# A change to a kernel

A Trainium2 kernel in Tile. Each change is traced through the code before it is run; then its result is given, and at the end why.

## The inputs

From the reference program:

~~~python
D_MODEL = 2048
BATCH = 1
SEQ = 1024
DEPTH = 1
N_GROUPS = 4
GROUP_W = D_MODEL // N_GROUPS
D_MIX = N_GROUPS * GROUP_W
N_IN_BLOCKS = 15
CONV_W = 3
HG_HEADS = 4
HG_DK = GROUP_W // HG_HEADS
HG_CHUNK = 64
F_FLOOR = 1e-30
DA_HEADS = 4
DA_DV = GROUP_W // DA_HEADS
DA_DQK = DA_DV // 2
Q_BLOCK = 128
MASK_VALUE = -1e30
SG_CHUNK = 128
SG_GROUPS = 4
SG_CH = GROUP_W // SG_GROUPS
PLE_DIM = 256
ALPHA = (2 * DEPTH) ** 0.25
BETA = (8 * DEPTH) ** -0.25
LN_EPS = 1e-5
RMS_EPS = 1e-6
kernel_name = "hybrid_parallel_groups_conv_hgrn2_diffattn_sgu"
_first_inputs = setup_inputs
_narrow_inputs = setup_inputs
~~~

The reference program's inputs, by name, type and shape:

~~~text
x: float32 [1, 1024, 2048]
p: float32 [1, 1, 1024, 256]
w_in: float32 [1, 2048, 7680]
conv_w: float32 [1, 3, 512]
hgrn_lb: float32 [1, 512]
hgrn_norm_g: float32 [1, 512]
diff_lambda: float32 [1, 4, 64]
diff_norm_g: float32 [1, 512]
sg_ln_g: float32 [1, 512]
sg_ln_b: float32 [1, 512]
sg_w: float32 [1, 4, 128, 128]
sg_b: float32 [1, 4, 128]
w_out: float32 [1, 2048, 2048]
ln_g: float32 [1, 2048]
ln_b: float32 [1, 2048]
w_pe: float32 [1, 256, 2048]
w_pg: float32 [1, 2048, 2048]
~~~

## The kernel

This version passes the check below. Parts that the changes do not touch are left out, as marked.

~~~python
import math
from contextlib import ExitStack
import concourse.bass as bass
import concourse.tile as tile
from concourse import mybir
from concourse._compat import with_exitstack
F32 = mybir.dt.float32
F32R = mybir.dt.float32r
U8 = mybir.dt.uint8
AF = mybir.ActivationFunctionType
ALU = mybir.AluOpType
AX = mybir.AxisListType
PSUM = bass.MemoryType.PSUM
P = 128
SEQ = 1024
D = 2048
H = 512
NK = D // P
# ... lines 19 to 23 left out
MASKED = -1e30
LN_EPS = 1e-5
RMS_EPS = 1e-6
QK_SCALE = 64 ** -0.5
LEVELS = (1, 2, 4, 8, 16, 32, 64)
MASKED_LEVELS = 5
A_B, A_C, A_X, B_Q, B_F, B_I, C_Q, C_K, C_V, D_U, D_V, G_A, G_B, G_C, G_D = range(15)
@with_exitstack
def trunk_kernel(
# ... lines 33 to 44 left out
    sg_wT: bass.AP,
    ln_rows: bass.AP,
    masks: bass.AP,
    tri: bass.AP,
    out: bass.AP,
):
    nc = tc.nc
    V, S, G, T = nc.vector, nc.scalar, nc.gpsimd, nc.tensor
    const = ctx.enter_context(tc.tile_pool(name="const", bufs=1))
# ... lines 54 to 60 stand in the diff
    y_dram = [tc.dram_tile([P, SEQ], F32, name=f"y_dram{k}") for k in range(NK)]
# ... lines 62 to 70 stand in the diff
    hg_g = lambda j: chan_sb[:, 16 + j : 17 + j]
    nhalf = const.tile([P, 8], F32, name="nhalf")
    V.memset(nhalf, -0.5)
    S.copy(nhalf[:, 0:1], nhalf[:, 1:2])
    idle = const.tile([P, P], mybir.dt.bfloat16, name="idle")
    V.memset(idle, 0.0)
    for r in range(46):
        ps_idle = mx.tile([P, P], F32, tag="mx", name="ps_idle")
        T.matmul(ps_idle, lhsT=idle, rhs=idle, start=True, stop=True)
    lbt = const.tile([P, 4, 4], F32, name="lbt")
    lb_max, lb_e, lb, one_lb = lbt[:, 0], lbt[:, 1], lbt[:, 2], lbt[:, 3]
    da_g = const.tile([P, 4], F32, name="da_g")
# ... lines 83 to 89 stand in the diff
        S.activation(lb_e, lb_e, AF.Exp)
        V.tensor_copy(one_lb, lb_e)
        V.reciprocal(one_lb, one_lb)
        V.tensor_tensor(lb_e, lb_e, one_lb, op=ALU.mult)
        V.tensor_copy(lb, lb_e)
# ... lines 95 to 103 stand in the diff
        V.tensor_tensor(lamp, lamw[:, 0::2, :], lamw[:, 1::2, :], op=ALU.mult)
        V.tensor_reduce(lamt[:, 0:2], lamp, axis=AX.X, op=ALU.add)
        S.activation(lamt[:, 2:4], lamt[:, 0:2], AF.Exp)
        V.tensor_tensor(lamt[:, 5:6], lamt[:, 3:4], lamt[:, 2:3], op=ALU.subtract)
        V.tensor_scalar_add(neg_lam, lamt[:, 5:6], -LAM_INIT)
    queue = []
    def step():
        while queue:
            if next(queue[0], queue) is not queue:
                return
            queue.pop(0)
    def drain():
        while queue:
            step()
    early = lambda: tc.high_priority(offset=4000)
    hs = lambda t, h: t[:, h * H : (h + 1) * H]
    ch = lambda t: t.rearrange("p (c t) -> p c t", t=P)
# ... lines 121 to 127 stand in the diff
    )
    sums_dram = {
# ... lines 130 to 144 stand in the diff
    t1_dram = [tc.dram_tile([P, SEQ], F32, name=f"t1_{g}") for g in range(NG)]
    nx_dram = {n: [tc.dram_tile([P, 2, H], F32, name=f"{n}_{q}") for q in range(4)] for n in ("N1", "N4")}
    def w_raw(g, r, c):
        t = rpool.tile([P, SEQ], F32, tag="raw", name=f"b{r}{c}_{g}")
        src = w_in[col(g, c), 2 * (r - 1) : 2 * r]
        nc.sync.dma_start(t.rearrange("p (q w) -> p q w", q=2), src.rearrange("q p w -> p q w"))
        return t
    def w_split(raw):
        hi = wpool.tile([P, SEQ], F32R, tag="wh", name="wh")
        lo = wpool.tile([P, SEQ], F32R, tag="wl", name="wl")
        split(raw, hi, lo)
        return hi, lo
    def products(ps, w, xc, start, stop, every=0):
        (wh, wl), (xh, xl) = w, xc
        for k in range(8):
            c = slice(k * P, (k + 1) * P)
            for i3, (w_, x_) in enumerate(((wh, xh), (wh, xl), (wl, xh))):
                T.matmul(
# ... lines 163 to 167 left out
                    skip_group_check=True,
# ... lines 169 to 175 left out
    with tc.tile_pool(name="first", bufs=1) as first:
        sm = lambda name: first.tile([P, 2, H], F32, tag="sm", bufs=4, name=name)
        def x_build(what):
            with early():
                hi, lo = ([act.tile([P, 4, H], F32R, tag="act", name=f"{what}{i}{g}") for g in range(2)] for i in "hl")
# ... lines 181 to 202 left out
        def w_sums(name, w_src, rows1, rows2, kk):
            src = lambda r, c: w_src[2 * c - 2 : 2 * c, (rows1, rows2)[r - 1][kk]].rearrange("n p w -> p n w")
            d = {t: sums_dram[name][t][kk] for t in ("t1", "t2", "t3", "t4")}
            b22, b12, b11 = (got(f"s{r}{c}", src(r, c)) for r, c in ((2, 2), (1, 2), (1, 1)))
            yield
            put(ALU.add, d["t3"], b22, b22, b12)
            put(ALU.add, d["t1"], b12, b12, b11)
            put(ALU.add, d["t2"], b11, b11, b22)
            b21 = got("s21", src(2, 1))
            yield
            put(ALU.add, d["t4"], b21, b21, b11)
        b, chain, evs = {}, {}, {}
        def first_w(what, g):
            with early():
                if what == "P1":
                    b[g] = {"11": w_raw(g, 1, 1)}
                    return w_split(b[g]["11"])
# ... lines 220 to 232 stand in the diff
                return w_split(b[g].pop("t3" if what == "P7" else "t4"))
        def first_product(what, g, w=None):
            w = w or first_w(what, g)
            if what == "P1":
                chain[g] = pp.tile([P, H], F32, tag="pp", name=f"a{g}")
            ps = chain[g]
            products(ps, w, xs[{"P1": "A11", "P6": "S2", "P7": "S3", "P4": "A22"}[what]], what == "P1", True)
            if what in ("P1", "P7"):
                evs[g] = epool.tile([P, 2, H], F32, tag="e", name=f"ev{g}")
            S.copy(evs[g][:, {"P1": 0, "P6": 1, "P7": 1, "P4": 0}[what], :], ps)
            if what in ("P6", "P4"):
                i = 0 if what == "P6" else 1
                nc.scalar.dma_start(stash[g][:, i : i + 3 : 2, :], evs[g])
        ax = lambda n, dt=F32R: first.tile([P, 4, H], dt, tag="ax", bufs=4, name=n)
# ... lines 247 to 295 left out
        queue.extend([x_sums(q) for q in range(4)] + [w_sums(*HALVES[0], kk) for kk in range(8)])
        for g in range(5, NG):
            first_product("P1", g)
            step()
            if g == NG - 1:
                x_build("N1")
            first_product("P7", g - 1)
            first_product("P6", g)
            if g == NG - 1:
                x_build("A12")
            first_product("P4", g - 1)
        first_product("P7", NG - 1)
# ... lines 308 to 319 stand in the diff
            return wt(("W", "x1")[turns[0] % 2])
        bank = lambda n: pp.tile([P, H], F32, tag="pp", name=n)
        def second_w(g, what):
            with early():
                if what == "t1":
                    t = rpool.tile([P, SEQ], F32, tag="raw", name=f"t1_{g}")
                    nc.sync.dma_start(t, t1_dram[g])
                else:
                    t = w_raw(g, 2, int(what))
                return w_split(t)
        es, pbs = {}, {}
        def second(g):
            if g < NG:
                with early():
                    es[g] = e = [epool.tile([P, SEQ], F32, tag="e", name=f"e{c}_{g}") for c in range(2)]
                    for c in (1, 0):
                        src = stash[g][:, 2 * c : 2 * c + 2, :]
# ... lines 337 to 340 left out
            if g > 0:
                pb, f = pbs.pop(g - 1), es.pop(g - 1)
                products(pb, second_w(g - 1, "2"), xs["N4"], False, True, 2)
                V.tensor_tensor(hs(f[1], 0), pb, hs(f[1], 0), op=ALU.subtract)
                done[g - 1](f)
            if g < NG:
                pc = bank(f"c{g}")
                products(pc, second_w(g, "1"), xs["A12"], True, True, 2)
                V.tensor_tensor(hs(e[0], 0), hs(e[0], 0), pc, op=ALU.add)
        h_dram = {(b, j): tc.dram_tile([P, SEQ], F32, name=f"h{b}_{j}") for b in (C_K, C_V, C_Q, B_F, B_I, B_Q, D_V, D_U) for j in range(4)}
        def keep(b, j, e):
            nc.sync.dma_start(h_dram[b, j], e)
        def back(b, j, t):
            nc.gpsimd.dma_start(t, h_dram[b, j])
            return t
        def transpose_to(dst, src):
            for b in range(2):
# ... lines 358 to 367 stand in the diff
            ss = small.tile([P, 8], F32, tag="ss", name="ss")
            V.tensor_reduce(ss, sq, axis=AX.X, op=ALU.add)
            V.tensor_scalar(ss, ss, 1.0 / P, RMS_EPS, op0=ALU.mult, op1=ALU.add)
            rstd = small.tile([P, 8], F32, tag="rstd", name="rstd")
            G.tensor_tensor(rstd, ss, nhalf, op=ALU.pow)
            V.tensor_tensor(o, o, rstd.unsqueeze(2).broadcast_to([P, 8, P]), op=ALU.mult)
        def finish(o, norm, gt, y, kb):
            gt, y = ch(gt), ch(y)
            for b in range(2):
                ps = mx.tile([P, 4, P], F32, tag="mx", name="yt")
                for c in range(4):
                    T.transpose(ps[:, c, :], o[:, 4 * b + c, :], ident)
                c4 = slice(4 * b, 4 * b + 4)
# ... lines 381 to 389 left out
        def chan_a(j, e):
            z, y = e
            V.tensor_tensor(z, z, y, op=ALU.mult)
            V.tensor_scalar_mul(y, z, conv_w(2, j))
            V.scalar_tensor_tensor(y[:, 1:], z[:, :-1], conv_w(1, j), y[:, 1:], op0=ALU.mult, op1=ALU.add)
            V.scalar_tensor_tensor(y[:, 2:], z[:, :-2], conv_w(0, j), y[:, 2:], op0=ALU.mult, op1=ALU.add)
            nc.sync.dma_start(ya_dram[j], y)
        def gate_a(j, e):
            y = epool.tile([P, SEQ], F32, tag="e", name=f"ya{j}")
            nc.sync.dma_start(y, ya_dram[j])
            V.tensor_tensor(y, y, e[0], op=ALU.mult)
            S.activation(e[1], e[1], AF.Silu)
            V.tensor_tensor(y, y, e[1], op=ALU.mult)
            nc.sync.dma_start(y_dram[j], y)
        def turned(t, e):
            transpose_to(ch(t), ch(e))
            return ch(t)
        def unit_b(j):
            k, f, qt, lw = wt("k1"), back(B_F, j, wt("l1")), back(B_Q, j, wt("q1")), wtE()
            iv = back(B_I, j, wtE())
            yield
# ... lines 411 to 417 stand in the diff
            S.activation(lw, lw, AF.Ln)
            S.activation(f, f, AF.Ln, scale=1.0 / SPLIT)
            V.tensor_tensor(f, f, lw, op=ALU.add)
            yield
            vtok = turned(wt("vt"), iv)
            yield
            yield from mix_b(j, k, f, qt, vtok)
        def mix_b(j, kt, lt, qt, vtok):
            at = ch(wt("a1"))
            G.memset(at, 0.0)
# ... lines 428 to 430 left out
                    psg = mx.tile([P, 8, m], F32, tag="mx", name="gram")
# ... lines 432 to 445 left out
                    psg = mx.tile([P, 4, P], F32, tag="mx", name="gram")
# ... lines 447 to 454 left out
            for li, m in enumerate(LEVELS):
# ... lines 456 to 459 left out
                if m == 1:
                    S.activation(sg(e)[:, :, 0, :], sg(lt)[:, :, 1, :], AF.Exp, scale=0.5)
                    S.activation(sg(e)[:, :, 1, :], sg(lt)[:, :, 1, :], AF.Exp, scale=-0.5)
                    rs, ls = wtV(), wtV()
                    V.tensor_tensor(sg(rs)[:, :, 0, :], sg(qt)[:, :, 0, :], sg(e)[:, :, 1, :], op=ALU.mult)
                    V.tensor_tensor(sg(rs)[:, :, 1, :], sg(qt)[:, :, 1, :], sg(e)[:, :, 0, :], op=ALU.mult)
                    V.tensor_tensor(ls, kt, e, op=ALU.mult)
                else:
                    V.tensor_tensor(sg(e)[:, :, 0, :], cl, sg(lt)[:, :, 0, :], op=ALU.subtract)
                    S.activation(sg(e)[:, :, 0, :], sg(e)[:, :, 0, :], AF.Exp)
                    S.activation(sg(e)[:, :, 1, :], sg(lt)[:, :, 1, :], AF.Exp)
                    ls = rs = wtV()
                    V.tensor_tensor(sg(ls)[:, :, 0, :], sg(kt)[:, :, 0, :], sg(e)[:, :, 0, :], op=ALU.mult)
                    V.tensor_tensor(sg(ls)[:, :, 1, :], sg(qt)[:, :, 1, :], sg(e)[:, :, 1, :], op=ALU.mult)
# ... lines 474 to 479 stand in the diff
            S.activation(e, e, AF.Exp)
            V.tensor_tensor(kt, kt, e, op=ALU.mult)
            S.activation(lt, lt, AF.Exp)
            V.tensor_tensor(qt, qt, lt, op=ALU.mult)
            yield
            yield
            ktok = ch(wtV())
            transpose_to(ktok, ch(kt))
            o = ch(wtE())
            yield
            state = None
            for b in range(2):
                psu = mx.tile([P, 4, P], F32, tag="mx", name="upd")
                for c in range(4 if b == 0 else 3):
                    T.matmul(psu[:, c, :], lhsT=ktok[:, 4 * b + c, :], rhs=vtok[:, 4 * b + c, :], start=True, stop=True)
                pso = mx.tile([P, 4, P], F32, tag="mx", name="hgo")
                for c in range(4):
                    cg = 4 * b + c
                    T.matmul(pso[:, c, :], lhsT=at[:, cg, :], rhs=vtok[:, cg, :], start=(c == 0), stop=False)
# ... lines 499 to 505 stand in the diff
                        V.scalar_tensor_tensor(
                            nxt, state, ch(lt)[:, cg, P - 1 : P], psu[:, c, :], op0=ALU.mult, op1=ALU.add
                        )
                    state = nxt
                    states.append(state)
                yield
                for c in range(4):
                    cg = 4 * b + c
                    if cg > 0:
                        T.matmul(pso[:, c, :], lhsT=ch(qt)[:, cg, :], rhs=states[c], start=False, stop=(c == 3))
                S.copy(o[:, 4 * b : 4 * b + 4, :], pso)
            gt = gate_back("v1", 4 + j)
            rms(o, wtV())
            for _ in range(8):
                yield
            finish(o, hg_g(j), gt, wt("o"), 4 + j)
        def unit_c(j):
            kraw, vraw, qraw = back(C_K, j, wt("o")), back(C_V, j, wtE()), back(C_Q, j, wtE())
            yield
            yield
            kh = [wt(t, dt=F32R) for t in ("l1", "q1")]
            kl = [wt(t, dt=F32R) for t in ("k1", "v1")]
            for mp in range(2):
                own = slice(64 * mp, 64 * mp + 64)
                oth = slice(64 - 64 * mp, 128 - 64 * mp)
                src, hi = kraw[own, :], kh[mp][own, :]
# ... lines 532 to 538 stand in the diff
            qs = [wt(t, dt=F32R) for t in ("a1", "x1")]
            for mp in range(2):
                own = slice(64 * mp, 64 * mp + 64)
                oth = slice(64 - 64 * mp, 128 - 64 * mp)
                src, hi = qraw[own, :], qs[mp][own, :]
                S.copy(hi, src)
                V.tensor_tensor(qs[mp][oth, :], src, hi.bitcast(F32), op=ALU.subtract)
            yield
            yield
            yield
            yield from mix_c(j, kh, kl, qs, vtok)
        def mix_c(j, kh, kl, qs, vtok):
            o = ch(wt("o"))
# ... lines 552 to 558 stand in the diff
                    for pi, (a, b) in enumerate(cuts):
                        psc = mx.tile([P, H], F32, tag="mx", name="sc")
                        tiles.append(psc)
                        lhs = qs[mp][:, i * P : (i + 1) * P]
                        T.matmul(psc[:, : b - a], lhsT=lhs, rhs=kh[mp][:, a:b], start=True, stop=False)
                        T.matmul(psc[:, : b - a], lhsT=lhs, rhs=kl[mp][:, a:b], start=False, stop=True)
                        if b == n:
                            dg = psc[:, b - a - P : b - a]
                            V.tensor_tensor(dg, dg, causal, op=ALU.add)
                        V.tensor_reduce(mxs[:, pi : pi + 1], psc[:, : b - a], axis=AX.X, op=ALU.max)
                    nm = small.tile([P, 1], F32, tag="nm", name="nm")
                    if len(cuts) == 1:
                        V.tensor_scalar_mul(nm, mxs[:, 0:1], -QK_SCALE)
# ... lines 572 to 590 stand in the diff
            def turn(i, a_t):
                at = ch(wtW())
                for b in range((i + 4) // 4):
                    kn = min(4, i + 1 - 4 * b)
# ... lines 595 to 604 stand in the diff
                for kb in range(i + 1):
                    T.matmul(pso, lhsT=at[:, kb, :], rhs=vtok[:, kb, :], start=(kb == 0), stop=(kb == i))
                S.activation(o[:, i, :], pso, AF.Copy, scale=rc[:, 0:1])
            last = None
            for i in range(NCH):
                a_t, rc = scores(i)
                yield
                if last is not None:
# ... lines 613 to 615 left out
                last = (i, turn(i, a_t), rc)
# ... lines 617 to 626 left out
        def values_d(j):
            if not vd:
                vd.extend(wt(t).rearrange("p (c w) -> p c w", c=2) for t in ("v1", "x1", "l1", "k1"))
            e = back(D_V, j, wtE())
            for _ in range(4):
                yield
            for b in range(2):
                ps = mx.tile([P, 4, P], F32, tag="mx", name="tr")
                for c in range(4):
                    T.transpose(ps[:, c, :], ch(e)[:, 4 * b + c, :], ident)
                for i in range(2):
                    S.copy(vd[2 * b + i][:, :, j * P : (j + 1) * P], ps[:, 2 * i : 2 * i + 2, :])
                yield
        def norm_d(ws_bias):
            rows = wt("q1")
            nc.gpsimd.dma_start(rows, sg_rows[0:1, 0 : 2 * H].broadcast_to([P, 2 * H]))
            ln_g, ln_b = rows[:, 0:H], rows[:, H:]
            brow = wt("vt")
            nc.gpsimd.dma_start(brow[:, 0:H], sg_rows[0:1, 2 * H :].broadcast_to([P, H]))
            nc.gpsimd.dma_start(brow[:, H:], sg_wT)
            bias = brow[:, 0:H].rearrange("p (g t) -> p g t", t=P)
            ws = brow[:, H:].rearrange("p (g t) -> p g t", t=P)
            V.tensor_tensor(ws, ws, tril_t.unsqueeze(1).broadcast_to([P, 4, P]), op=ALU.mult)
            ws_bias.extend((ws, bias))
            mv = small.tile([P, 8, 2], F32, tag="mv", name="mv", bufs=1)
            for c in range(8):
                st = small.tile([P, 6], F32, tag="st", name="st")
                V.bn_stats(st, vd[c // 2][:, c % 2, :])
                V.bn_aggr(mv[:, c, :], st)
            rstd = small.tile([P, 8], F32, tag="rstd", name="rstd")
            ve = small.tile([P, 8], F32, tag="ss", name="ve")
            V.tensor_scalar_add(ve, mv[:, :, 1], LN_EPS)
            G.tensor_tensor(rstd, ve, nhalf, op=ALU.pow)
            for c in range(8):
                t = vd[c // 2][:, c % 2, :]
                V.scalar_tensor_tensor(t, t, mv[:, c, 0:1], ln_g, op0=ALU.subtract, op1=ALU.mult)
                V.scalar_tensor_tensor(t, t, rstd[:, c : c + 1], ln_b, op0=ALU.mult, op1=ALU.add)
                yield
        def unit_d(j, ws_bias):
            ws, bias = ws_bias
# ... lines 667 to 671 left out
                ps = mx.tile([P, 4, P], F32, tag="mx", name="sv")
# ... lines 673 to 686 left out
        done, ws_bias = {}, []
        def kept(g, more=()):
            def end(e):
                for (b, j), t in zip(PAIRS[g], e):
                    if b in (G_B, G_C):
                        gate_out(j + 4 * (b == G_B), t)
                    else:
                        if b == D_V:
                            S.activation(t, t, AF.Gelu_apprx_tanh)
                        keep(b, j, t)
                queue.extend(more)
            return end
        def kept_d(j):
            def end(e):
                S.activation(e[0], e[0], AF.Gelu_apprx_tanh)
                S.activation(e[1], e[1], AF.Silu)
                V.tensor_tensor(e[0], e[0], e[1], op=ALU.mult)
# ... lines 704 to 823 stand in the diff
        def onto_z(m, n, ps):
            V.tensor_tensor(z[m][:, n, :], z[m][:, n, :], ps, op=ALU.add)
        def stats_of(ms, ns):
            for m in ms:
                for n in ns:
                    V.bn_stats(stats[m][:, n, :], z[m][:, n, :])
        def evict(ps, put):
            with first_of_all():
                for n, m in pairs:
                    if ps[n] is not None:
                        put(n, m, ps[n][m])
        def pg_sums():
            name, w_src, rows1, rows2 = HALVES[1]
            for kk in range(8):
                ta, tb = (tail.tile([P, 2, 2, H], F32, tag=t, name=f"{t}{kk}") for t in ("lg", "lb"))
                b = {"22": ta[:, 0], "12": ta[:, 1], "11": tb[:, 0], "21": tb[:, 1]}
                for rc, t in b.items():
                    r, c = int(rc[0]), int(rc[1])
                    src = w_src[2 * c - 2 : 2 * c, (rows1, rows2)[r - 1][kk]]
                    nc.gpsimd.dma_start(t, src.rearrange("n p w -> p n w"))
                yield
                yield
                yield
                for t, o, i in (("t3", "22", "12"), ("t1", "12", "11"), ("t2", "11", "22"), ("t4", "21", "11")):
# ... lines 848 to 855 stand in the diff
        evict(psa, lambda n, m, ps: into_z(m, n + 2, ps, ALU.subtract))
        product(ops2, "S3", "t3", psa, cont=True)
        evict(psa, lambda n, m, ps: into_z(4 + m, n + 2, ps, ALU.subtract))
        product(ops2, "A22", "t4", psa, cont=True)
# ... lines 860 to 872 stand in the diff
                mv = tail.tile([P, 2], F32, tag="lnmv", name="lnmv", bufs=8)
                V.bn_aggr(mv, stats[m])
                rstd = tail.tile([P, 2], F32, tag="lnr", name="lnr", bufs=8)
                V.tensor_scalar_add(rstd[:, 0:1], mv[:, 1:2], LN_EPS)
                G.tensor_tensor(rstd[:, 1:2], rstd[:, 0:1], nhalf[:, 0:1], op=ALU.pow)
                mvs.append((mv, rstd))
            for n in range(4):
                for m in range(4):
                    mv, rstd = mvs[m]
                    t = z[4 * h + m][:, n, :]
                    V.scalar_tensor_tensor(t, t, mv[:, 0:1], lg[:, n, :], op0=ALU.subtract, op1=ALU.mult)
                    V.scalar_tensor_tensor(t, t, rstd[:, 1:2], lbias[:, n, :], op0=ALU.mult, op1=ALU.add)
# ... lines 885 to 888 left out
        def turn(h, lag):
            for _ in range(lag):
                yield
            for n in range(4):
                xt[n, h] = act.tile([P, 4, H], F32, tag="act", name=f"xt{n}{h}")
                for m in range(4):
                    ps = mx.tile([P, 4, P], F32, tag="mx", name="xt")
# ... lines 896 to 903 left out
        drain()
# ... lines 905 to 911 left out
        drain()
        held = lambda name: [act.tile([P, 4, H], F32, tag="act", name=f"{name}{n}") for n in range(2)]
# ... lines 914 to 916 left out
        for n in range(2):
# ... lines 918 to 921 left out
            if n == 0:
                drain()
# ... lines 924 to 930 left out
        drain()
        psa = [banks(0), banks(1)]
# ... lines 933 to 950 left out
        def ends(n, sg, half):
            wr, wh, wl = raw_tile("pe"), raw_tile("peh", F32R), raw_tile("pel", F32R)
# ... lines 953 to 960 left out
                ps = mx.tile([P, H], F32, tag="mx", name="pse")
# ... lines 962 to 983 left out
        def n4_build(kk):
            if kk % 4 == 0:
                n4.append([act.tile([P, 4, H], F32R, tag="act", name=f"n4{len(n4)}{i}") for i in range(2)])
            split(ops3.a_comb("N4", kk), *(t[:, kk % 4 : kk % 4 + 2, :] for t in n4[-1]))
        n4_of = lambda kk: [t[:, kk % 4 : kk % 4 + 2, :] for t in n4[kk // 4]]
        for n in range(2):
            psc = [None, None]
            psc[n] = banks(0)
            more = lambda kk: n4_build(kk) if n == 1 and kk % 2 == 0 else step()
# ... lines 993 to 1001 left out
        drain()
def _layout(inputs):
# ... lines 1004 to 1007 left out
    tiles = lambda w: w.reshape(w.shape[0] // P, P, 4, H).transpose(2, 0, 1, 3)
    cols = lambda v: v.reshape(-1, 4, P).transpose(2, 0, 1).reshape(P, -1)
    i, t = np.arange(P)[:, None], np.arange(P)[None, :]
    masks = [((i // (2 * m) == t // (2 * m)) & (i % (2 * m) < m) & (t % (2 * m) >= m)) for m in LEVELS[:MASKED_LEVELS]]
    masks[0] = masks[0] | (i == t)
    tri = [i == t, np.where(t <= i, 0.0, MASKED), i <= t]
# ... lines 1014 to 1031 left out
def kernel(**inputs):
# ... lines 1033 to 1037 left out
    for name, a in _layout(inputs).items():
        a = _np.ascontiguousarray(a)
        arrays[f"in_{name}_dram"] = a
        args.append(
            nc.dram_tensor(f"in_{name}_dram", a.shape, mybir.dt.from_np(a.dtype), kind="ExternalInput").ap()
        )
    args.append(nc.dram_tensor("out_0_dram", (SEQ, D), F32, kind="ExternalOutput").ap())
# ... lines 1045 to 1048 left out
~~~

## The check

Each version is built for the chip and then run in the instruction-level simulator with its race detector on. The run must end, and the outputs must be finite and agree with the reference within bounds. A version can fail by a data race, a semaphore race, a deadlock, NaN or inf, wrong values, a read of memory that it has not written, or a refusal by the build. The simulator fills memory that was never written with NaN and refuses most reads of bytes that still belong to an earlier tile. Tile gives a tile its slot at its first write; tiles of one tag take their slots in the order in which the code first writes them, while other ready work may be reordered; a deadlock over slots is found when the kernel is built.

## Change 1, to the kernel above

~~~diff
--- before.py
+++ after.py
@@ -54,7 +54,7 @@
     small = ctx.enter_context(tc.tile_pool(name="small", bufs=4))
     act = ctx.enter_context(tc.tile_pool(name="act", bufs=12))
     wpool = ctx.enter_context(tc.tile_pool(name="wpool", bufs=2))
-    rpool = ctx.enter_context(tc.tile_pool(name="rpool", bufs=5))
+    rpool = ctx.enter_context(tc.tile_pool(name="rpool", bufs=6))
     epool = ctx.enter_context(tc.tile_pool(name="epool", bufs=5))
     pp = ctx.enter_context(tc.tile_pool(name="pp", bufs=4, space=PSUM))
     mx = ctx.enter_context(tc.tile_pool(name="mx", bufs=4, space=PSUM))
@@ -62,9 +62,7 @@
     ya_dram = [tc.dram_tile([P, SEQ], F32, name=f"ya_dram{k}") for k in range(4)]
     g_dram = [tc.dram_tile([P, SEQ], F32, name=f"g_dram{k}") for k in range(8)]
     xln_dram = [tc.dram_tile([P, D], F32, name=f"xln_dram{m}") for m in range(NCH)]
-    tri_sb = const.tile([P, 3, P], F32, name="tri_sb")
-    ident, causal, tril_t = tri_sb[:, 0, :], tri_sb[:, 1, :], tri_sb[:, 2, :]
-    masks_sb = const.tile([P, MASKED_LEVELS, P], U8, name="masks_sb")
+    ident = const.tile([P, P], F32, name="ident")
     chan_sb = const.tile([P, 24], F32, name="chan_sb")
     conv_w = lambda tap, j: chan_sb[:, 4 * tap + j : 4 * tap + j + 1]
     lb_raw = chan_sb[:, 12:16]
@@ -83,7 +81,7 @@
     lamt = const.tile([P, 8], F32, name="lamt")
     neg_lam = lamt[:, 4:5]
     def small_setup(pool):
-        nc.gpsimd.dma_start(tri_sb, tri)
+        nc.gpsimd.dma_start(ident, tri[:, 0, :])
         nc.gpsimd.dma_start(chan_sb, chan)
         V.tensor_copy(lb_max, lb_raw)
         V.tensor_tensor(lb_e, lb_raw, lb_max, op=ALU.subtract)
@@ -95,9 +93,6 @@
         V.tensor_tensor(lb, lb, lb_e, op=ALU.subtract)
         V.tensor_scalar(one_lb, lb, -1.0, 1.0, op0=ALU.mult, op1=ALU.add)
         V.tensor_scalar_mul(da_g, chan_sb[:, 20:24], 1.0 - LAM_INIT)
-        mask_in = pool.tile([P, MASKED_LEVELS, P], mybir.dt.int32, tag="sm", bufs=4, name="mask_in")
-        nc.gpsimd.dma_start(mask_in, masks)
-        V.tensor_copy(masks_sb, mask_in)
         lamw = pool.tile([P, 4, 64], F32, tag="sm", bufs=4, name="lamw")
         nc.gpsimd.dma_start(lamw, lam_in.broadcast_to([P, 4, 64]))
         lamp = pool.tile([P, 2, 64], F32, tag="sm", bufs=4, name="lamp")
@@ -121,7 +116,7 @@
     def split(raw, hi, lo):
         S.copy(hi, raw)
         V.tensor_tensor(lo, raw, hi.bitcast(F32), op=ALU.subtract)
-    YORD = (2, 1, 3, 0)
+    YORD = (2, 3, 0, 1)
     HALVES = (
         ("o", w_out, [4 * g + k for g in YORD[:2] for k in range(4)], [4 * g + k for g in YORD[2:] for k in range(4)]),
         ("g", w_pg, list(range(8)), list(range(8, 16))),
@@ -130,15 +125,12 @@
         name: {t: [tc.dram_tile([P, 2, H], F32, name=f"{name}{t}_{kk}") for kk in range(8)] for t in ("t1", "t2", "t3", "t4")}
         for name, *_ in HALVES
     }
-    PAIRS = []
-    for j in range(4):
-        PAIRS += [((C_K, j), (C_V, j)), ((C_Q, j), (G_C, j))]
-    for j in range(4):
-        PAIRS += [((B_F, j), (B_I, j)), ((B_Q, j), (G_B, j))]
-    PAIRS += [((D_V, 0), (D_V, 1)), ((D_V, 2), (D_V, 3))]
-    PAIRS += [((D_U, j), (G_D, j)) for j in range(4)]
-    for j in range(4):
-        PAIRS += [((A_C, j), (A_X, j)), ((A_B, j), (G_A, j))]
+    u_c = [[((C_K, j), (C_V, j)), ((C_Q, j), (G_C, j))] for j in range(4)]
+    u_b = [[((B_F, j), (B_I, j)), ((B_Q, j), (G_B, j))] for j in range(4)]
+    u_a = [[((A_C, j), (A_X, j)), ((A_B, j), (G_A, j))] for j in range(4)]
+    u_d = [((D_U, j), (G_D, j)) for j in range(4)]
+    PAIRS = [((D_V, 0), (D_V, 1)), ((D_V, 2), (D_V, 3))] + u_c[0] + u_d[:2] + u_c[1] + u_d[2:] + u_c[2]
+    PAIRS += u_a[0] + u_c[3] + u_a[1] + u_b[0] + u_b[1] + u_a[2] + u_b[2] + u_b[3] + u_a[3]
     NG = len(PAIRS)
     col = lambda g, c: 4 * PAIRS[g][c - 1][0] + PAIRS[g][c - 1][1]
     stash = [tc.dram_tile([P, 4, H], F32, name=f"stash{g}") for g in range(NG)]
@@ -220,13 +212,12 @@
                 if what == "P6":
                     if "11" not in b[g]:
                         b[g]["11"] = w_raw(g, 1, 1)
-                    b11, b12, b22 = b[g]["11"], w_raw(g, 1, 2), w_raw(g, 2, 2)
+                    b11, b12, b22, b21 = b[g]["11"], w_raw(g, 1, 2), w_raw(g, 2, 2), w_raw(g, 2, 1)
                     V.tensor_tensor(b22, b22, b12, op=ALU.add)
                     V.tensor_tensor(b12, b12, b11, op=ALU.add)
                     nc.scalar.dma_start(t1_dram[g], b12)
                     V.tensor_tensor(b11, b11, b22, op=ALU.add)
                     w = w_split(b11)
-                    b21 = w_raw(g, 2, 1)
                     V.tensor_tensor(b21, b21, b11, op=ALU.add)
                     b[g] = {"t3": b22, "t4": b21}
                     return w
@@ -308,12 +299,109 @@
         x_build("N4")
         first_product("P4", NG - 1)
         drain()
+    ys = {}
+    first_of_all = lambda: tc.high_priority(offset=8000)
+    raw_tile = lambda name, dt=F32: rpool.tile([P, 2, H], dt, tag="raw", name=name)
+    etile = lambda name, dt=F32: epool.tile([P, 2, H], dt, tag="e", name=name)
+    USES = {
+        "S2": ("11", "21", "22"), "S3": ("11", "21"), "N1": ("21", "22"), "N4": ("11", "12", "21", "22"),
+        **{f"A{rc}": (rc,) for rc in ("11", "12", "21", "22")},
+    }
+    class Operands:
+        def __init__(self, name, w_src, rows1, rows2, a):
+            self.name, self.w, self.rows, self.a = name, w_src, (rows1, rows2), a
+            self.dram = sums_dram[name]
+        def b(self, what, kk, n=None):
+            s = raw_tile(what)
+            if what[0] == "b":
+                r, c = int(what[1]), int(what[2])
+                k = self.rows[r - 1][kk]
+                if n is None:
+                    nc.sync.dma_start(s, self.w[2 * c - 2 : 2 * c, k].rearrange("n p w -> p n w"))
+                else:
+                    nc.sync.dma_start(s, self.w[2 * c - 2 + n, k : k + 2].rearrange("k p w -> p k w"))
+            else:
+                src = self.dram[what]
+                if n is None:
+                    nc.sync.dma_start(s, src[kk])
+                else:
+                    for i in range(2):
+                        nc.sync.dma_start(s[:, i, :], src[kk + i][:, n, :])
+            return s
+        def a_comb(self, what, kk):
+            a = {rc: self.a(int(rc[0]), int(rc[1]), kk) for rc in USES[what]}
+            if what[0] == "A":
+                src = a[what[1:]]
+            else:
+                src = etile("at")
+                if what == "S3":
+                    V.tensor_tensor(src, a["11"], a["21"], op=ALU.subtract)
+                else:
+                    V.tensor_tensor(src, a["21"], a["22"], op=ALU.subtract)
+                if what in ("S2", "N4"):
+                    V.tensor_tensor(src, src, a["11"], op=ALU.subtract)
+                if what == "N4":
+                    V.tensor_tensor(src, src, a["12"], op=ALU.add)
+            return src
+        def a_split(self, what, kk):
+            hi, lo = etile("ah", F32R), etile("al", F32R)
+            split(self.a_comb(what, kk), hi, lo)
+            return hi, lo
+        def b_split(self, raw):
+            hi = wpool.tile([P, 2, H], F32R, tag="wh", name="th")
+            lo = wpool.tile([P, 2, H], F32R, tag="wl", name="tl")
+            split(raw, hi, lo)
+            return hi, lo
+    def product(ops, a, b, ps, n=None, more=lambda kk: None, cont=False, a_kept=None):
+        for kk in range(8):
+            with early():
+                if n is None:
+                    wh, wl = ops.b_split(ops.b(b, kk))
+                elif kk % 2 == 0:
+                    wh, wl = ops.b_split(ops.b(b, kk, n))
+                if kk % 2 == 0:
+                    ah, al = ops.a_split(a, kk) if a_kept is None else a_kept(kk)
+            for nn in (0, 1) if n is None else (n,):
+                wi = nn if n is None else kk % 2
+                for m in range(4):
+                    t = slice(m * P, (m + 1) * P)
+                    for i3, (l, w) in enumerate(((ah, wh), (al, wh), (ah, wl))):
+                        T.matmul(
+                            ps[nn][m],
+                            lhsT=l[:, kk % 2, t],
+                            rhs=w[:, wi, :],
+                            start=(not cont and kk == 0 and i3 == 0),
+                            stop=(kk == 7 and i3 == 2),
+                            skip_group_check=True,
+                        )
+            more(kk)
+            step()
+    def banks(n):
+        pool, tag = ((pp, "pp"), (mx, "mx"))[n]
+        return [pool.tile([P, H], F32, tag=tag, name=f"tk{n}{m}") for m in range(4)]
+    pairs = [(n, m) for n in range(2) for m in range(4)]
+    ops2 = Operands(
+        *HALVES[0],
+        lambda r, c, kk: ys[YORD[2 * (c - 1) + kk // 4], r - 1][:, kk % 4 : kk % 4 + 2, :],
+    )
+    xt = {}
+    ops3 = Operands(
+        *HALVES[1],
+        lambda r, c, kk: xt[2 * (c - 1) + kk // 4, r - 1][:, kk % 4 : kk % 4 + 2, :],
+    )
     with tc.tile_pool(name="work", bufs=1) as work:
         wt = lambda tag, shape=(P, SEQ), dt=F32, bufs=None: work.tile(
             list(shape), dt, tag=tag, name=tag, **({} if bufs is None else {"bufs": bufs})
         )
         wtE = lambda dt=F32: wt("E", dt=dt, bufs=2)
         wtW = lambda dt=F32: wt("W", dt=dt)
+        tri_sb = wt("tri", (P, 2, P))
+        causal, tril_t = tri_sb[:, 0, :], tri_sb[:, 1, :]
+        masks_sb = wt("masks", (P, MASKED_LEVELS, P), U8)
+        nc.sync.dma_start(tri_sb, tri[:, 1:, :])
+        mask_in = wt("k1", (P, MASKED_LEVELS, P), mybir.dt.int32)
+        nc.sync.dma_start(mask_in, masks)
+        G.tensor_copy(masks_sb, mask_in)
         turns = [0]
         def wtV():
             turns[0] += 1
@@ -358,10 +446,7 @@
                 ps = mx.tile([P, 4, P], F32, tag="mx", name="tr")
                 for c in range(4):
                     T.transpose(ps[:, c, :], src[:, 4 * b + c, :], ident)
-                if b == 0:
-                    S.copy(dst[:, 4 * b : 4 * b + 4, :], ps)
-                else:
-                    V.tensor_copy(dst[:, 4 * b : 4 * b + 4, :], ps)
+                S.copy(dst[:, 4 * b : 4 * b + 4, :], ps)
         def rms(o, sq):
             sq = ch(sq)
             G.tensor_tensor(sq, o, o, op=ALU.mult)
@@ -411,7 +496,7 @@
             yield
             S.activation(k, f, AF.Sigmoid, scale=-1.0)
             S.activation(f, f, AF.Sigmoid)
-            V.tensor_scalar_mul(k, k, one_lb[:, j : j + 1])
+            S.activation(k, k, AF.Copy, scale=one_lb[:, j : j + 1])
             V.tensor_scalar(f, f, one_lb[:, j : j + 1], lb[:, j : j + 1], op0=ALU.mult, op1=ALU.add)
             V.tensor_scalar_max(lw, f, SPLIT)
             V.tensor_scalar(f, f, F_FLOOR, SPLIT, op0=ALU.max, op1=ALU.min)
@@ -474,6 +559,7 @@
                 V.tensor_tensor(sg(lt)[:, :, 1, :], sg(lt)[:, :, 1, :], cl, op=ALU.add)
                 yield
                 yield
+                yield
                 gram(li, m, ls, rs)
             e = wtE()
             V.tensor_tensor(ch(e), ch(lt)[:, :, P - 1 : P].broadcast_to([P, 8, P]), ch(lt), op=ALU.subtract)
@@ -499,7 +585,7 @@
                 states = [state]
                 for c in range(4 if b == 0 else 3):
                     cg = 4 * b + c
-                    nxt = small.tile([P, P], F32, tag="state", name="state", bufs=4)
+                    nxt = wt("state", (P, P), bufs=4)
                     if cg == 0:
                         V.tensor_copy(nxt, psu[:, c, :])
                     else:
@@ -532,7 +618,7 @@
                 S.copy(hi, src)
                 S.copy(kh[mp][oth, :], src)
                 V.tensor_tensor(kl[mp][own, :], src, hi.bitcast(F32), op=ALU.subtract)
-                V.tensor_tensor(kl[mp][oth, :], src, hi.bitcast(F32), op=ALU.subtract)
+                S.copy(kl[mp][oth, :], kl[mp][own, :].bitcast(F32))
             yield
             vtok = turned(wt("vt"), vraw)
             yield
@@ -552,7 +638,8 @@
             def scores(i):
                 n = (i + 1) * P
                 cuts = [(0, n)] if n <= H else [(0, n // 2), (n // 2, n)]
-                es, sums = [], []
+                es = []
+                sm = small.tile([P, 2, 2], F32, tag="sm", name="sm")
                 for mp in range(2):
                     tiles = []
                     mxs = small.tile([P, 2], F32, tag="mxs", name="mxs")
@@ -572,19 +659,16 @@
                     else:
                         V.tensor_scalar(nm, mxs[:, 0:1], mxs[:, 1:2], -QK_SCALE, op0=ALU.max, op1=ALU.mult)
                     e = wtE()
-                    sm = small.tile([P, 2], F32, tag="sm", name="sm")
                     for pi, (a, b) in enumerate(cuts):
                         S.activation(
-                            e[:, a:b], tiles[pi][:, : b - a], AF.Exp, bias=nm, scale=QK_SCALE, accum_out=sm[:, pi : pi + 1]
+                            e[:, a:b], tiles[pi][:, : b - a], AF.Exp, bias=nm, scale=QK_SCALE, accum_out=sm[:, mp, pi : pi + 1]
                         )
-                    if len(cuts) == 2:
-                        V.tensor_tensor(sm[:, 0:1], sm[:, 0:1], sm[:, 1:2], op=ALU.add)
                     es.append(e)
-                    sums.append(sm[:, 0:1])
+                if len(cuts) == 2:
+                    V.tensor_tensor(sm[:, :, 0], sm[:, :, 0], sm[:, :, 1], op=ALU.add)
                 rc = small.tile([P, 4], F32, tag="rc", name="rc")
-                V.reciprocal(rc[:, 0:1], sums[0])
-                V.reciprocal(rc[:, 1:2], sums[1])
-                V.scalar_tensor_tensor(rc[:, 2:3], sums[0], neg_lam, rc[:, 1:2], op0=ALU.mult, op1=ALU.mult)
+                V.reciprocal(rc[:, 0:2], sm[:, :, 0])
+                V.scalar_tensor_tensor(rc[:, 2:3], sm[:, 0, 0:1], neg_lam, rc[:, 1:2], op0=ALU.mult, op1=ALU.mult)
                 a_t = es[0]
                 V.scalar_tensor_tensor(a_t[:, :n], es[1][:, :n], rc[:, 2:3], a_t[:, :n], op0=ALU.mult, op1=ALU.add)
                 return a_t, rc
@@ -595,10 +679,7 @@
                     pst = mx.tile([P, 4, P], F32, tag="mx", name="att")
                     for c in range(kn):
                         T.transpose(pst[:, c, :], ch(a_t)[:, 4 * b + c, :], ident)
-                    if b == 0:
-                        S.copy(at[:, 4 * b : 4 * b + kn, :], pst[:, :kn, :])
-                    else:
-                        V.tensor_copy(at[:, 4 * b : 4 * b + kn, :], pst[:, :kn, :])
+                    S.copy(at[:, 4 * b : 4 * b + kn, :], pst[:, :kn, :])
                 return at
             def values(i, at, rc):
                 pso = mx.tile([P, P], F32, tag="mx", name="pv")
@@ -704,120 +785,44 @@
                 keep(D_U, j, e[0])
                 queue.append(unit_d(j, ws_bias))
             return end
-        for j in range(8):
-            done[2 * j] = kept(2 * j)
-            done[2 * j + 1] = kept(2 * j + 1, [(unit_c, unit_b)[j // 4](j % 4)])
-        done[16] = kept(16, [values_d(0), values_d(1)])
-        done[17] = kept(17, [values_d(2), values_d(3), norm_d(ws_bias)])
-        for j in range(4):
-            done[18 + j] = kept_d(j)
-            done[22 + 2 * j] = lambda e, j=j: chan_a(j, e)
-            done[23 + 2 * j] = lambda e, j=j: gate_a(j, e)
+        for g, ((blk, j), _) in enumerate(PAIRS):
+            if blk in (C_K, B_F):
+                done[g] = kept(g)
+            elif blk in (C_Q, B_Q):
+                done[g] = kept(g, [(unit_c if blk == C_Q else unit_b)(j)])
+            elif blk == D_V:
+                done[g] = kept(g, [values_d(j), values_d(j + 1)] + ([norm_d(ws_bias)] if j == 2 else []))
+            elif blk == D_U:
+                done[g] = kept_d(j)
+            else:
+                done[g] = lambda e, f=chan_a if blk == A_C else gate_a, j=j: f(j, e)
         for g in range(NG + 1):
             second(g)
+        def y_in(g, h):
+            ys[g, h] = act.tile([P, 4, H], F32, tag="act", name=f"y{g}{h}")
+            for kk in range(4):
+                nc.sync.dma_start(ys[g, h][:, kk, :], y_dram[4 * g + kk][:, h * H : (h + 1) * H])
+        while len(queue) > 1:
+            step()
+        for h in range(2):
+            for g in YORD[:2]:
+                y_in(g, h)
+        psa = [banks(0), None]
+        product(ops2, "A11", "b11", psa, n=0)
         drain()
-        ys = {}
-        for g in YORD:
-            for h in range(2):
-                ys[g, h] = act.tile([P, 4, H], F32, tag="act", name=f"y{g}{h}")
-                for kk in range(4):
-                    nc.sync.dma_start(ys[g, h][:, kk, :], y_dram[4 * g + kk][:, h * H : (h + 1) * H])
+        for h in (1, 0):
+            for g in YORD[2:]:
+                y_in(g, h)
     with tc.tile_pool(name="tail", bufs=1, reuse_waits="tile") as tail:
-        first_of_all = lambda: tc.high_priority(offset=8000)
-        raw_tile = lambda name, dt=F32: rpool.tile([P, 2, H], dt, tag="raw", name=name)
         act2 = lambda name: tail.tile([P, 4, H], F32, tag="act2", bufs=4, name=name)
-        etile = lambda name, dt=F32: epool.tile([P, 2, H], dt, tag="e", name=name)
-        USES = {
-            "S2": ("11", "21", "22"), "S3": ("11", "21"), "N1": ("21", "22"), "N4": ("11", "12", "21", "22"),
-            **{f"A{rc}": (rc,) for rc in ("11", "12", "21", "22")},
-        }
-        class Operands:
-            def __init__(self, name, w_src, rows1, rows2, a):
-                self.name, self.w, self.rows, self.a = name, w_src, (rows1, rows2), a
-                self.dram = sums_dram[name]
-            def b(self, what, kk, n=None):
-                s = raw_tile(what)
-                if what[0] == "b":
-                    r, c = int(what[1]), int(what[2])
-                    k = self.rows[r - 1][kk]
-                    if n is None:
-                        nc.sync.dma_start(s, self.w[2 * c - 2 : 2 * c, k].rearrange("n p w -> p n w"))
-                    else:
-                        nc.sync.dma_start(s, self.w[2 * c - 2 + n, k : k + 2].rearrange("k p w -> p k w"))
-                else:
-                    src = self.dram[what]
-                    if n is None:
-                        nc.sync.dma_start(s, src[kk])
-                    else:
-                        for i in range(2):
-                            nc.sync.dma_start(s[:, i, :], src[kk + i][:, n, :])
-                return s
-            def a_comb(self, what, kk):
-                a = {rc: self.a(int(rc[0]), int(rc[1]), kk) for rc in USES[what]}
-                if what[0] == "A":
-                    src = a[what[1:]]
-                else:
-                    src = etile("at")
-                    if what == "S3":
-                        V.tensor_tensor(src, a["11"], a["21"], op=ALU.subtract)
-                    else:
-                        V.tensor_tensor(src, a["21"], a["22"], op=ALU.subtract)
-                    if what in ("S2", "N4"):
-                        V.tensor_tensor(src, src, a["11"], op=ALU.subtract)
-                    if what == "N4":
-                        V.tensor_tensor(src, src, a["12"], op=ALU.add)
-                return src
-            def a_split(self, what, kk):
-                hi, lo = etile("ah", F32R), etile("al", F32R)
-                split(self.a_comb(what, kk), hi, lo)
-                return hi, lo
-            def b_split(self, raw):
-                hi = wpool.tile([P, 2, H], F32R, tag="wh", name="th")
-                lo = wpool.tile([P, 2, H], F32R, tag="wl", name="tl")
-                split(raw, hi, lo)
-                return hi, lo
-        def product(ops, a, b, ps, n=None, more=lambda kk: None, cont=False, a_kept=None):
-            for kk in range(8):
-                with early():
-                    if n is None:
-                        wh, wl = ops.b_split(ops.b(b, kk))
-                    elif kk % 2 == 0:
-                        wh, wl = ops.b_split(ops.b(b, kk, n))
-                    if kk % 2 == 0:
-                        ah, al = ops.a_split(a, kk) if a_kept is None else a_kept(kk)
-                for nn in (0, 1) if n is None else (n,):
-                    wi = nn if n is None else kk % 2
-                    for m in range(4):
-                        t = slice(m * P, (m + 1) * P)
-                        for i3, (l, w) in enumerate(((ah, wh), (al, wh), (ah, wl))):
-                            T.matmul(
-                                ps[nn][m],
-                                lhsT=l[:, kk % 2, t],
-                                rhs=w[:, wi, :],
-                                start=(not cont and kk == 0 and i3 == 0),
-                                stop=(kk == 7 and i3 == 2),
-                                skip_group_check=True,
-                            )
-                more(kk)
-                step()
-        def banks(n):
-            pool, tag = ((pp, "pp"), (mx, "mx"))[n]
-            return [pool.tile([P, H], F32, tag=tag, name=f"tk{n}{m}") for m in range(4)]
-        pairs = [(n, m) for n in range(2) for m in range(4)]
-        ops2 = Operands(
-            *HALVES[0],
-            lambda r, c, kk: ys[YORD[2 * (c - 1) + kk // 4], r - 1][:, kk % 4 : kk % 4 + 2, :],
-        )
-        xt = {}
-        ops3 = Operands(
-            *HALVES[1],
-            lambda r, c, kk: xt[2 * (c - 1) + kk // 4, r - 1][:, kk % 4 : kk % 4 + 2, :],
-        )
         z = [None] * 8
         def z_in(i):
-            m = i // 2 + 4 * (i % 2)
-            z[m] = act2(f"z{m}") if m < 4 else act.tile([P, 4, H], F32, tag="act", name=f"z{m}")
-            nc.sync.dma_start(z[m].rearrange("p n w -> p (n w)"), x[m * P : (m + 1) * P, :])
+            for k in (2 * i, 2 * i + 1):
+                h, c, m = k // 8, k // 4 % 2, k // 8 * 4 + k % 4
+                if c == 0:
+                    z[m] = act2(f"z{m}") if m < 4 else act.tile([P, 4, H], F32, tag="act", name=f"z{m}")
+                src = x[m * P : (m + 1) * P, 2 * c * H : 2 * (c + 1) * H].rearrange("p (n w) -> p n w", w=H)
+                nc.sync.dma_start(z[m][:, 2 * c : 2 * c + 2, :], src)
         stats = [tail.tile([P, 4, 6], F32, tag=f"stats{m}", name="stats") for m in range(8)]
         def into_z(m, n, ps, op):
             V.scalar_tensor_tensor(z[m][:, n, :], z[m][:, n, :], ALPHA, ps, op0=ALU.mult, op1=op)
@@ -848,8 +853,8 @@
                     tc.keep_in_program_order(V.tensor_tensor(b[o], b[o], b[i], op=ALU.add))
                     nc.gpsimd.dma_start(sums_dram[name][t][kk], b[o])
                 yield
-        psa = [banks(0), banks(1)]
-        product(ops2, "A11", "b11", psa, more=z_in)
+        psa[1] = banks(1)
+        product(ops2, "A11", "b11", psa, n=1, more=z_in)
         queue.append(pg_sums())
         evict(psa, lambda n, m, ps: into_z(m, n, ps, ALU.add))
         product(ops2, "S2", "t2", psa, cont=True)
@@ -860,13 +865,14 @@
         evict(psa, lambda n, m, ps: into_z(4 + m, n, ps, ALU.add))
         stats_of(range(4, 8), (0, 1))
         psb = [banks(0), banks(1)]
+        product(ops2, "N1", "t1", psb)
+        evict(psb, lambda n, m, ps: onto_z(4 + m, n + 2, ps))
+        stats_of(range(4, 8), (2, 3))
+        drain()
         lg = tail.tile([P, 4, H], F32, tag="lg", name="lg")
         lbias = tail.tile([P, 4, H], F32, tag="lb", name="lbias")
         nc.sync.dma_start(lg.rearrange("p n w -> p (n w)"), ln_rows[0:1, :].broadcast_to([P, D]))
         nc.sync.dma_start(lbias.rearrange("p n w -> p (n w)"), ln_rows[1:2, :].broadcast_to([P, D]))
-        product(ops2, "N1", "t1", psb)
-        evict(psb, lambda n, m, ps: onto_z(4 + m, n + 2, ps))
-        stats_of(range(4, 8), (2, 3))
         def norm(h):
             mvs = []
             for m in range(4 * h, 4 * h + 4):
~~~

### Trace

Step 1. The hunks in order, no judgement yet.
- `rpool` goes from 5 to 6 slots (4 KiB each). `tri_sb` and `masks_sb` leave `const`, and `ident` alone stays there.
- `small_setup` loads `ident` from `tri[:, 0, :]`, and the mask load goes.
- `YORD` becomes (2, 3, 0, 1). It feeds `HALVES`, `w_sums` and `ops2`.
- `PAIRS` is reordered: D_V twice, then C0, D_U 0-1, C1, D_U 2-3, C2, A0, C3, A1, B0, B1, A2, B2, B3, A3.
- P6 takes `w_raw(g, 2, 1)` earlier.
- `Operands`, `product`, `banks` and others move before `work`. `tri_sb` and `masks_sb` become tiles of `work`, with `mask_in` in tag `k1`.
- Copies in `transpose_to` and `turn` go to S. One scaling in `unit_b` goes to S. `mix_b` gets one more `yield`. `state` moves from `small` to `work`. `kl` is filled through an S copy. `sm` becomes [P, 2, 2].
- The `done` table is built from `PAIRS`. The y loads are split, and `A11*b11` is split into n=0 and n=1.
- `z_in` loads by halves. The `lg`/`lb` loads move after N1, behind a `drain()`.

Step 2. Space. `rpool` adds 4096 bytes in every phase. `const` gives back 1024 + 640 = 1664 and `small` gives back 4 x 512 = 2048. `work` takes 1024 + 640 + 2048. The net is +4096 during `work` and +384 elsewhere. The pool total cannot be formed from the printed lines, so some risk of a refusal stays here and cannot be sized.

Step 3. Masks and triangles. Is anything read before it is written? `nc.sync.dma_start(tri_sb, tri[:, 1:, :])` fills [P, 2, P], index 0 is the causal plane and index 1 the `i <= t` plane, as the names now say. `mask_in` holds 5 x 128 x 4 = 2560 bytes, under a 4096-byte `k1` slot, and `G.tensor_copy(masks_sb, mask_in)` works SBUF to SBUF, which GpSimd may do. `ident` is written in `small_setup`. These close.

Step 4. P6 raw tiles. In the loop from g = 5, the live ones at P6 of g are `11` of g, `t4` of g-1, and then 12, 22 and 21: five. There `t3` of g-1 was consumed by P7 of g-1. Six slots cover this.

Step 5. `sm` and `rc`. Each `accum_out` writes `sm[:, mp, pi]`. With one cut only pi=0 is written, and only `sm[:, :, 0]` is read. With two cuts the add reads both written columns. `V.reciprocal(rc[:, 0:2], sm[:, :, 0])` has shape [P, 2] on both sides. The values stay as before. `kl[mp][oth]` takes the low part just computed in `kl[mp][own]`, between starts at 0 and 64, which gives the same numbers.

Step 6. The work queue. `step` only ever advances `queue[0]`, and `extend` and `append` add at the end, so it is a FIFO. By hand with the new `PAIRS`:
- done[0] adds `values_d(0)` and `values_d(1)`.
- done[1] adds `values_d(2)`, `values_d(3)` and `norm_d`.
- done[3] (C_Q, 0) adds `unit_c(0)`.
- done[4] and done[5] add `unit_d(0)` and `unit_d(1)`.
- done[7] adds `unit_c(1)`, and done[8] and done[9] add `unit_d(2)` and `unit_d(3)`.

The order is therefore values_d x4, norm_d, unit_c(0), unit_d(0), unit_d(1), unit_c(1), unit_d(2), unit_d(3). In the earlier list all four `unit_d` followed `norm_d` with nothing between.

Step 7. Does something live from `norm_d` to `unit_d` in tags that `unit_c` takes? `values_d` says `vd.extend(wt(t)... for t in ("v1", "x1", "l1", "k1"))`, guarded by `if not vd`, so the four tiles are made once for all of group D. `work` has `bufs=1` and `wt` passes no other count, so each tag has one slot. `norm_d` also puts `ws` and `bias` in `brow = wt("vt")` and passes them on by `ws_bias`. `unit_d` begins with `ws, bias = ws_bias`. No hunk renames these tags.

`unit_c(0)` asks for `kh` in `l1` and `q1`, `kl` in `k1` and `v1`, `vtok` in `vt`, and `qs` in `a1` and `x1`. It wants all four tags of `vd` and the tag of `brow`.

Step 8. Is that stale data or a wait? Tile gives the slot at the first write and frees the old tile only after all its accessors. The first write to the new `l1` tile is `S.copy(hi, src)` with mp=0, so it needs the last reader of the old `l1`. `unit_d` is traced later than `unit_c(0)`, and its last member follows `unit_c(1)`. Its vd-reading lines are left out, but `ws` and `bias` are unpacked there and the "sv" tile is the spatial product of `vd`. The new `l1` therefore waits for `unit_d(3)`. No old bytes are overwritten, so this is not a wrong-value case.

Step 9. Could the scheduler run the `unit_d` work first and break the wait? `unit_d` fills `ps = mx.tile([P, 4, P], F32, tag="mx", name="sv")`. Tiles of tag `mx` are first written in code order. Before it come the `mx` tiles of `unit_c(0)`: "tr" from `turned(wt("vt"), vraw)`, then "sc" from the matmul reading `kh[mp]`. The "sc" matmul needs `kh`, which needs the `l1` slot, which needs the `unit_d` reads. Those need "sv", which cannot get its slot before "sc" has its own. The ring is closed.

The same ring runs through `vt`: `vtok` waits for `brow`, whose readers are in `unit_d`, and the `mx` tiles "sc" that `unit_d` queues behind need `vtok` only later, but `o` and `E` tiles of `unit_c(0)` are held meanwhile. Even if `unit_d(0)` slipped through, `unit_d(2)` and `unit_d(3)` stand behind all of `unit_c(1)` in `mx`, and `unit_c(1)` needs the same `l1`.

Step 10. The split tail. `while len(queue) > 1: step()` leaves at most `unit_b(3)`, so C and D of `y_dram` are written before `y_in` for YORD[:2] = 2, 3. Groups 0 and 1 are loaded after `drain()`. `ys` needs 8 of 12 `act` slots, and the z tiles 4-7 take the other 4. `psa[0]` uses `pp` while `unit_b(3)` uses `mx`. In `product` with n=0, b rows k and k+1 are neighbours inside one y group. This closes.

Step 11. `z_in`: i=0 gives k=0 and 1, with c=0 and m=0, 1. i=2 gives k=4 and 5, with c=1 and m=0, 1, on tiles already made. i=7 gives k=14 and 15, with c=1 and m=6, 7. All sixteen halves are loaded. `lg` and `lb` share tags with the `pg_sums` tiles, and the new `drain()` stands before them, so the order holds.

Step 12. Weighing. The ring of step 9 does not depend on timing: one-slot tags held by `vd` and `brow` across a unit that asks for those same tags, with the PSUM tag order forbidding `unit_d` to overtake. It is met while the kernel is built. The unsized space question of step 2 is only possible. The forecast is a slot deadlock found by the build.

Verdict before the run: it deadlocks (chance of passing: 4 in 100).

### Result

The version deadlocked.

~~~text
DeadlockException: Deadlock detected!
Tile l1_5355 (needed by I-5359, InstTensorCopy from kernel.py::618) is waiting for a slot of tag 'l1' (without tag= or offset=, a tile's tag is its name) of pool 'work' (bufs=1); all of that tag's slots are held by l1_4914.
Tile x1_5405 (needed by I-5408, InstTensorCopy from kernel.py::630) is waiting for a slot of tag 'x1' (without tag= or offset=, a tile's tag is its name) of pool 'work' (bufs=1); all of that tag's slots are held by x1_4913.
Tile v1_5358 (needed by I-5365, InstTensorTensor from kernel.py::620) is waiting for a slot of tag 'v1' (without tag= or offset=, a tile's tag is its name) of pool 'work' (bufs=1); all of that tag's slots are held by v1_4912.
Tile vt_5373 (needed by I-5379, InstTensorCopy from kernel.py::449) is waiting for a slot of tag 'vt' (without tag= or offset=, a tile's tag is its name) of pool 'work' (bufs=1); all of that tag's slots are held by vt_5186.
Tile a1_6047 (needed by I-6048, InstDMACopy from kernel.py::442) is waiting for a slot of tag 'a1' (without tag= or offset=, a tile's tag is its name) of pool 'work' (bufs=1); all of that tag's slots are held by a1_5404.
Tile th_10656 (needed by I-10658, InstTensorCopy from kernel.py::117) is waiting for a slot of tag 'wh' of pool 'wpool' (bufs=2); all of that tag's slots are held by th_10555, th_10611.
Tile t2_11149 (needed by I-11150, InstDMACopy from kernel.py::326) is waiting for a slot of tag 'raw' of pool 'rpool' (bufs=6); all of that tag's slots are held by b11_10654, b11_10708, b11_10981, b11_11023, b11_11061, b11_11103.
If the tiles on a line above must be live at the same time, raise bufs= for their tag or give some of them another tag.
  line 1051, in kernel: with tile.TileContext(nc) as tc:
~~~

## Trying a fix

Steps 7 to 9 found this fault. `l1_4914`, `x1_4913`, `v1_4912` are `vd` tiles and `vt_5186` is `brow`; `l1_5355` and `vt_5373` belong to `unit_c(0)`. Queueing every `unit_d` before any `unit_c` ends those holds; `wh` and `raw` lines are likely downstream.

~~~diff
--- before.py
+++ after.py
@@ -130,5 +130,5 @@
     u_a = [[((A_C, j), (A_X, j)), ((A_B, j), (G_A, j))] for j in range(4)]
     u_d = [((D_U, j), (G_D, j)) for j in range(4)]
-    PAIRS = [((D_V, 0), (D_V, 1)), ((D_V, 2), (D_V, 3))] + u_c[0] + u_d[:2] + u_c[1] + u_d[2:] + u_c[2]
+    PAIRS = [((D_V, 0), (D_V, 1)), ((D_V, 2), (D_V, 3))] + u_d + u_c[0] + u_c[1] + u_c[2]
     PAIRS += u_a[0] + u_c[3] + u_a[1] + u_b[0] + u_b[1] + u_a[2] + u_b[2] + u_b[3] + u_a[3]
     NG = len(PAIRS)
~~~

The FIFO becomes four `values_d`, `norm_d`, four `unit_d`, then the C and B units, so the last readers of `vd` and `brow` precede every new claim on their tags. All 26 pairs remain, `unit_b(3)` still ends the queue, and no tile grows. The remaining risk is a fault hidden behind this one in the split tail, where `product` overlaps `unit_b(3)`. A pass is likely. Chance of passing: 82 in 100.

The patched version passed the check.

The pass confirms that the reordered `PAIRS` cures the deadlock; the patched version was not run on a chip. The forecast's "All 26 pairs remain" is false: the list keeps all 30. Given up is the alternation of the first C and D units, while the rest of the new order stays. Separate tags for `vd` and `brow` could be another place to mend, not tried here, but only if space for five more 4096-byte slots is freed elsewhere.

## Why change 1 failed

The deciding rule is that a slot is freed only after its tile's last use. It comes from Tile's slot handling, and the message names the holders. The first kernel had the same one-slot tags, and adjacency protected it: its `PAIRS` put the four D_U pairs directly after the two D_V pairs, so no other unit stood between `norm_d` and the last `unit_d`.

On a chip. The build stops while the instructions are being ordered, so no program exists and nothing reaches a chip.

The trace in hindsight. Steps 6 to 8 decided it: the FIFO order, the shared one-slot tags, and the wait of `l1` for `unit_d(3)`.

One clause of step 9 is false: `the mx tiles "sc" that unit_d queues behind need vtok only later`. The "sc" matmuls read only `qs`, `kh` and `kl`, never `vtok`. Step 9 closed the ring through `mx`, but the message has no `mx` line. It prints instead a wait on `a1`, a tag that step 7 listed for `unit_c` and never followed. Its holder `a1_5404` is `qs[0]` of `unit_c(0)`, and the waiting load is likely that of `unit_d(0)`, in left-out lines. Step 7 also says too much with `so each tag has one slot`: `wtE` gives tag `E` two slots and `state` has four, though the `vd` and `brow` tags each have one. Steps 8 and 9 rested on left-out `unit_d` lines for the `vd` reads, and so did the try.

The recounted totals of step 2 (+4096 and +384) hold, leaving aside `sm`, whose tile goes from 8 to 16 bytes per partition. Its space doubt is settled, since the patched version keeps `bufs=6` and passes. That version also keeps the code of steps 10 and 11.

To carry over. When a change reorders units of work that share tags, list every tile that lives across several units. A unit placed between its writer and its last reader that asks for the same tag, with no other slot of the tag free or coming free, waits for that reader. Check that the reader does not in turn wait for that unit, through another tag's slot or through the order of first writes in a tag.
